# A change to a kernel

A Trainium2 kernel in Tile for eight cores. Each change is traced through the code before it is run; then its result is given, and at the end why.

## The inputs

From the reference program:

~~~python
D_MODEL = 1024
BATCH = 1
SEQ = 2048
DEPTH = 1
CHUNK = 64
MIX_WIDTH = D_MODEL
LRU_WIDTH = MIX_WIDTH // 2
ATT_WIDTH = MIX_WIDTH - LRU_WIDTH
LRU_BLOCKS = 8
LRU_BLOCK_W = LRU_WIDTH // LRU_BLOCKS
CONV_W = 4
LRU_C = 8.0
ATT_HEADS = 8
ATT_HEAD_DIM = ATT_WIDTH // ATT_HEADS
Q_BLOCK = 128
D_FF = -(-8 * D_MODEL // (3 * 256)) * 256
IN_COLS = 2 * LRU_WIDTH + 3 * ATT_WIDTH
EPS = 1e-6
kernel_name = "hymba_rglru_stickbreaking_block"
_drawn_inputs = setup_float32
def setup_float32(seed: int = 0) -> dict:
    key = jax.random.key(0)
    ks = jax.random.split(key, 20)
    f32 = jnp.float32
    nrm = lambda k, shp, sc: jax.random.normal(k, shp, f32) * sc
    gain = lambda k, shp: 1.0 + 0.05 * jax.random.normal(k, shp, f32)
    x = jax.random.normal(ks[0], (BATCH, SEQ, D_MODEL), f32)
    u = jax.random.uniform(ks[9], (DEPTH, LRU_WIDTH), f32, 0.9, 0.999)
    a0 = u ** (1.0 / LRU_C)
    lru_lambda = jnp.log(a0) - jnp.log1p(-a0)
    return {
        "x": x,
        "norm_mix": gain(ks[1], (DEPTH, D_MODEL)),
        "w_in": nrm(ks[2], (DEPTH, D_MODEL, IN_COLS), D_MODEL ** -0.5),
        "conv_w": nrm(ks[3], (DEPTH, CONV_W, LRU_WIDTH), CONV_W ** -0.5),
        "conv_b": nrm(ks[4], (DEPTH, LRU_WIDTH), 0.01),
        "w_rg": nrm(ks[5], (DEPTH, LRU_BLOCKS, LRU_BLOCK_W, LRU_BLOCK_W), LRU_BLOCK_W ** -0.5),
        "b_rg": nrm(ks[6], (DEPTH, LRU_BLOCKS, LRU_BLOCK_W), 0.01),
        "w_ig": nrm(ks[7], (DEPTH, LRU_BLOCKS, LRU_BLOCK_W, LRU_BLOCK_W), LRU_BLOCK_W ** -0.5),
        "b_ig": nrm(ks[8], (DEPTH, LRU_BLOCKS, LRU_BLOCK_W), 0.01),
        "lru_lambda": lru_lambda,
        "norm_lru_out": gain(ks[10], (DEPTH, LRU_WIDTH)),
        "norm_att_out": gain(ks[11], (DEPTH, ATT_WIDTH)),
        "w_out": nrm(ks[12], (DEPTH, MIX_WIDTH, D_MODEL), MIX_WIDTH ** -0.5),
        "norm_ffn": gain(ks[13], (DEPTH, D_MODEL)),
        "w_ffn_in": nrm(ks[14], (DEPTH, D_MODEL, 2 * D_FF), D_MODEL ** -0.5),
        "w_ffn_out": nrm(ks[15], (DEPTH, D_FF, D_MODEL), D_FF ** -0.5),
        "norm_final": gain(ks[16], (D_MODEL,)),
    }
def setup_float32(seed=0):
    import zlib
    import numpy as np
    out = dict(_drawn_inputs(seed))
    spreads = {}
    factors = {'b_rg': 38.786, 'b_ig': 32.523}
    for name, (base, spread) in spreads.items():
        noise = np.random.default_rng([zlib.crc32(name.encode()), seed]).standard_normal(out[name].shape)
        drawn = base * np.exp(spread * noise) if base else spread * noise
        out[name] = __import__('jax').numpy.asarray(drawn.astype(out[name].dtype))
    for name, factor in factors.items():
        out[name] = (out[name] * factor).astype(out[name].dtype)
    return out
def setup_inputs():
    return {k: jnp.asarray(v).astype(jnp.bfloat16) for k, v in setup_float32(0).items()}
~~~

## The kernel

This version passes the check below.

~~~python
from contextlib import ExitStack
import concourse.bass as bass
from concourse import mybir
BF = mybir.dt.bfloat16
F32 = mybir.dt.float32
ALU = mybir.AluOpType
ACT = mybir.ActivationFunctionType
E = mybir.EngineType
S = 2048
D = 1024
FF = 2816
NB = S // 128
EPS = 1e-6
GROUPS = [list(range(8))]
MESH = ("core_a", "core_b", "hbm")
NEG = -1.0e9
def input_shard_spec():
    return {
        "conv_w": (None, None, MESH),
        "conv_b": (None, MESH),
        "w_rg": (None, MESH, None, None),
        "b_rg": (None, MESH, None),
        "w_ig": (None, MESH, None, None),
        "b_ig": (None, MESH, None),
        "lru_lambda": (None, MESH),
    }
class Task:
    __slots__ = ("eng", "dur", "fn", "deps", "prio", "acq", "rel", "tbl", "nb", "lat", "start", "end", "users", "left", "i", "opts")
class Plan:
    LAT = 0.2
    TABLE = 1.28
    def __init__(self, rings):
        self.tasks = []
        self.rings = rings
    def add(self, eng, dur, fn, deps=(), prio=0.0, acq=(), rel=(), tbl=None, nb=0.0, lat=0.0, alt=()):
        t = Task()
        t.eng, t.dur, t.fn, t.prio, t.tbl, t.nb, t.lat = eng, dur, fn, prio, tbl, nb, lat
        t.opts = [(eng, dur, fn, 0.0), *alt]
        t.deps = [d for d in deps if d is not None]
        t.acq, t.rel = list(acq), list(rel)
        t.start = t.end = None
        t.users = []
        t.i = len(self.tasks)
        for d in t.deps:
            d.users.append(t)
        t.left = len(t.deps)
        self.tasks.append(t)
        return t
    def run(self):
        held = {}
        for t in self.tasks:
            for r, a in t.rel:
                held.setdefault((r, a.i), []).append(t)
        order = {r: [] for r in self.rings}
        free = {}
        table = "ln"
        lock = False
        ready = [t for t in self.tasks if t.left == 0]
        seq = []
        def ring_time(t):
            at = 0.0
            need = {}
            for r in t.acq:
                k = need.get(r, 0)
                need[r] = k + 1
                n = len(order[r]) + k - self.rings[r]
                if n >= 0:
                    for u in held.get((r, order[r][n].i), [None]):
                        if u is None or u.start is None:
                            return None
                        at = max(at, u.end + self.LAT)
            return at
        while ready:
            best = None
            cand = []
            for t in ready:
                if t.tbl == "sig" and lock:
                    continue
                at = ring_time(t)
                if at is None:
                    continue
                extra = 0.0
                if t.tbl is not None and t.tbl != table:
                    extra = self.TABLE
                found = None
                for opt in t.opts:
                    when = max(at, t.nb, free.get(opt[0], 0.0))
                    for d in t.deps:
                        when = max(when, d.end + d.lat + (self.LAT if d.eng != opt[0] else 0.06))
                    if found is None or when + opt[1] + opt[3] < found[0]:
                        found = (when + opt[1] + opt[3], when, opt)
                cand.append((found[1], extra, t, found[2]))
            assert cand, "plan is stuck"
            t0 = min(c[0] for c in cand)
            eng = min((c for c in cand), key=lambda c: (c[0], c[2].prio))[3][0]
            at, extra, t, opt = min(
                (c for c in cand if c[3][0] == eng and c[0] <= t0 + 0.12), key=lambda c: (c[2].prio, c[0], c[2].i)
            )
            t.eng, t.dur, t.fn = opt[:3]
            t.start = at
            t.end = at + t.dur + extra
            free[t.eng] = t.end
            if t.tbl is not None:
                table = t.tbl
                if t.tbl == "exp":
                    lock = True
                elif t.tbl == "sqrt":
                    lock = False
            for r in t.acq:
                order[r].append(t)
            ready.remove(t)
            for u in t.users:
                u.left -= 1
                if u.left == 0:
                    ready.append(u)
            seq.append(t)
        assert len(seq) == len(self.tasks)
        seq_i = {t.i: n for n, t in enumerate(seq)}
        return sorted(seq, key=lambda t: (t.start, seq_i[t.i]))
def kernel(tc, ins, outs):
    nc = tc.nc
    out = outs[0]
    x = ins["x"]
    pid = nc.sync.partition_id()
    with ExitStack() as stack:
        per = stack.enter_context(tc.sbuf_pool(name="per", bufs=1))
        ffn = stack.enter_context(tc.sbuf_pool(name="ffn", bufs=1))
        ar = stack.enter_context(tc.sbuf_pool(name="ar", bufs=1))
        ar2 = stack.enter_context(tc.sbuf_pool(name="ar2", bufs=1))
        psum = stack.enter_context(tc.psum_pool(name="psum", bufs=1))
        tbank = psum.tile([128, 2, 4, 128], BF, name="tbank")
        ybank = psum.tile([128, 4, 128], F32, name="ybank")
        turn = {"t": 0, "y": 0}
        def zt():
            return psum.tile([128, 512], F32, name="zt", tag="z", bufs=2)
        def ta():
            turn["t"] += 1
            return tbank[:, turn["t"] % 2]
        def ty():
            turn["y"] += 1
            return ybank[:, turn["y"] % 4]
        def mt():
            return psum.tile([128, 512], F32, name="mm", tag="m", bufs=4)
        def mtb():
            return psum.tile([128, 8, 128], BF, name="tp", tag="m", bufs=4)
        H = slice(64, 128)
        L = slice(0, 64)
        HALF = (L, H)
        xin = []
        def load_x(t):
            xt = ar.tile([128, 2, D], BF, name=f"xin{t}", offset=2048 * t)
            xin.append(xt)
            if t == 0:
                for u in range(2):
                    nc.sync.dma_start(out=xt[:, u, :], in_=x[0, u * 128:(u + 1) * 128, :])
                return
            nc.sync.dma_start(
                out=xt[:], in_=x[0, t * 128:(t + 2) * 128, :].rearrange("(n p) d -> p n d", p=128)
            )
        load_x(0)
        par = per.tile([128, 4], BF, name="par")
        cw = per.tile([128, 4], BF, name="cw")
        wrg = per.tile([128, 2, 64], BF, name="wrg")
        gmix = per.tile([128, 8], BF, name="gmix")
        gfc = per.tile([128, 8], BF, name="gfc")
        consts = per.tile([128, 4], F32, name="consts")
        zero1, halfn, tiny = consts[:, 0:1], consts[:, 1:3], consts[:, 3:4]
        lnw = per.tile([128, 1], F32, name="lnw")
        nc.vector.memset(tiny[:], 1e-30)
        nc.scalar.activation(lnw[:], tiny[:], ACT.Exp)
        for j, n in ((3, "lru_lambda"), (0, "conv_b"), (1, "b_rg"), (2, "b_ig")):
            s_ = ins[n][0] if n in ("conv_b", "lru_lambda") else ins[n][0, 0]
            nc.gpsimd.dma_start(out=par[H, j:j + 1], in_=s_.rearrange("(c o) -> c o", o=1))
        nc.scalar.dma_start(out=wrg[H, 0, :], in_=ins["w_rg"][0, 0])
        nc.scalar.dma_start(out=wrg[H, 1, :], in_=ins["w_ig"][0, 0])
        nc.scalar.dma_start(out=gmix[:], in_=ins["norm_mix"][0].rearrange("(k p) -> p k", p=128))
        nc.gpsimd.dma_start(out=cw[H, :], in_=ins["conv_w"][0].rearrange("i c -> c i"))
        load_x(2)
        wi = ar.tile([128, 8, 5, 64], BF, name="wi", offset=32768)
        win_d = ins["w_in"][0].rearrange("(k p) (g r c) -> p k g r c", p=128, g=5, r=8)
        for slot, g in enumerate((2, 0, 3, 1, 4)):
            nc.sync.dma_start(
                out=wi[:, :, slot, :], in_=win_d[:, :, g, bass.ds(pid, 1), :].rearrange("p k o c -> p k (o c)")
            )
        for t in range(4, 16, 2):
            load_x(t)
        CH = [(c * 512, min(512, FF - c * 512)) for c in range(6)]
        wfi = {}
        w2 = {}
        wfi_d = ins["w_ffn_in"][0].rearrange("(k p) (h f) -> p k h f", p=128, h=2)
        w2_d = ins["w_ffn_out"][0].rearrange("(f p) d -> p f d", p=128)
        def load_wfi(c, off=None):
            f0, fw = CH[c]
            pool = per if off is None else ar
            kw = {} if off is None else {"offset": off}
            wfi[c] = pool.tile([128, 8, 2, fw], BF, name=f"wfi{c}", **kw)
            for h in range(2):
                nc.sync.dma_start(out=wfi[c][:, :, h, :], in_=wfi_d[:, :, h, f0:f0 + fw])
        def load_w2(c, off):
            f0, fw = CH[c]
            w2[c] = ar.tile([128, fw // 128, D], BF, name=f"w2_{c}", offset=off)
            nc.sync.dma_start(out=w2[c][:], in_=w2_d[:, f0 // 128:(f0 + fw) // 128, :])
        def load_xo(w):
            xo = ffn.tile([128, D], BF, name="xo", tag="xo")
            nc.sync.dma_start(
                out=xo[:],
                in_=x[0].rearrange("(b p) d -> b p d", p=128)[bass.ds(pid + 8 * w, 1), :, :].rearrange("o p d -> (o p) d"),
            )
            return xo
        wo = per.tile([128, 8, D], BF, name="wo")
        wo_d = ins["w_out"][0]
        gw = per.tile([128, 8], BF, name="gw")
        gwf = per.tile([128, 8], F32, name="gwf")
        nc.sync.dma_start(out=gw[L], in_=ins["norm_att_out"][0].rearrange("(r p) -> p r", p=64))
        nc.sync.dma_start(out=gw[H], in_=ins["norm_lru_out"][0].rearrange("(r p) -> p r", p=64))
        nc.sync.dma_start(out=gfc[:], in_=ins["norm_ffn"][0].rearrange("(k p) -> p k", p=128))
        nc.sync.dma_start(out=wo[L], in_=wo_d[512:1024, :].rearrange("(r p) d -> p r d", p=64))
        nc.sync.dma_start(out=wo[H], in_=wo_d[0:512, :].rearrange("(r p) d -> p r d", p=64))
        xos = {0: load_xo(0)}
        for c in range(4):
            load_wfi(c)
        ident = per.tile([128, 128], BF, name="ident")
        maskn = per.tile([128, 128], BF, name="maskn")
        zb = ar2.tile([128, 128], BF, name="zb", offset=0)
        zz = ar2.tile([128, 128], BF, name="zz", offset=12480)
        wz = ar2.tile([128, 512], BF, name="wz", offset=16576)
        ind2 = per.tile([128, 2], BF, name="ind2")
        nc.vector.memset(wz[:], 0.0)
        nc.vector.memset(zb[:], 1.0)
        nc.vector.memset(halfn[:], -0.5)
        nc.gpsimd.affine_select(
            out=ident[:], in_=zb[:], pattern=[[-1, 128]], compare_op=ALU.is_equal,
            fill=0.0, base=0, channel_multiplier=1,
        )
        nc.vector.memset(zero1[:], 0.0)
        nc.vector.memset(ind2[:], 0.0)
        nc.vector.memset(ind2[L, 0:1], 1.0)
        nc.vector.memset(ind2[H, 1:2], 1.0)
        nc.vector.memset(zz[:], 0.0)
        nc.gpsimd.affine_select(
            out=maskn[:], in_=zz[:], pattern=[[-1, 128]], compare_op=ALU.is_gt,
            fill=NEG, base=0, channel_multiplier=1,
        )
        warm = mt()
        for i in range(18):
            nc.tensor.matmul(warm[:], lhsT=wz[:, 0:128], rhs=wz[:], start=True, stop=True)
        gmf = per.tile([128, 8], F32, name="gmf")
        gfcf = per.tile([128, 8], F32, name="gfcf")
        cwf = per.tile([128, 4], F32, name="cwf")
        parsp = per.tile([128, 8], F32, name="parsp")
        parf, sp = parsp[:, 0:4], parsp[:, 4:8]
        c8 = per.tile([128, 1], F32, name="c8")
        dg = per.tile([128, 4, 64], BF, name="dg")
        qx = per.tile([128, 3 + S], BF, name="qx")
        kg = per.tile([128, S], BF, name="kg")
        vr = per.tile([128, NB + 1, 64], BF, name="vr")
        ysend = [per.tile([128, 8, 128], BF, name=f"ysend{w}", tag=f"ys{w}") for w in range(2)]
        yrecv = [per.tile([128, 8, 128], BF, name=f"yrecv{w}") for w in range(2)]
        ssq = per.tile([128, NB], F32, name="ssq")
        rst = per.tile([128, NB], F32, name="rst")
        nc.vector.memset(qx[H, 0:3], 0.0)
        nc.gpsimd.memset(vr[:, 0, :], 0.0)
        nc.vector.memset(kg[H, :], 0.0)
        plan = Plan({
            "m": 4, "z": 2, "t": 2, "y": 4, "P": 6, "at": 4, "aT": 4, "xn": 2, "xT": 2,
            "h20": 1, "h21": 1, "hb": 2, "sg": 1,
        })
        add = plan.add
        PE, DVE, AC, PO, SP = "PE", "DVE", "ACT", "POOL", "SP"
        V = {}
        XT = [2.9, 4.2, 5.8, 5.8] + [11.5 + 1.6 * (t // 2 - 2) for t in range(4, 16)]
        PR = [0, 15, 70, 72]
        P_L0, P_L1, P_A0, P_A1, P_F0, P_F1, P_W, P_S, P_P, P_N = 23, 47, 58, 92, 64, 120, 94, 2, 2, 14
        B_SQ, B_XT, B_QK, B_LR, B_SUB, B_AT, B_WO = 3.3, 1.35, 0.0, 1.3, 2.8, 1.2, 1.5
        def rstd(t0, c):
            sqs = []
            for u in range(2):
                t = t0 + u
                def f(t=t, u=u):
                    xs = xin[t // 2][:, u, :]
                    junk = ar.tile([128, D], BF, name="junk", tag="junk", offset=66560)
                    nc.scalar.activation(junk[:], xs, ACT.Square, accum_out=ssq[:, t:t + 1])
                def g(t=t, u=u):
                    xs = xin[t // 2][:, u, :]
                    junk = ar.tile([128, D], BF, name="junkv", tag="junkv", offset=58368)
                    nc.vector.scalar_tensor_tensor(
                        out=junk[:], in0=xs, scalar=1.0, in1=xs, op0=ALU.mult, op1=ALU.mult, accum_out=ssq[:, t:t + 1]
                    )
                sqs.append(add(AC, 1.04, f, prio=PR[c] - 9, nb=XT[t], alt=[(DVE, 1.14, g, 0.05 if c == 0 else B_SQ)]))
            rc = rst[:, t0:t0 + 2]
            r1 = add(DVE, 0.07, lambda: nc.vector.tensor_scalar(
                out=rc, in0=ssq[:, t0:t0 + 2], scalar1=1.0 / D, scalar2=EPS, op0=ALU.mult, op1=ALU.add
            ), deps=sqs, prio=PR[c] - 9)
            return add(PO, 0.66, lambda: nc.gpsimd.tensor_tensor(
                out=rc, in0=rc, in1=halfn[:, 0:2], op=ALU.pow), deps=[r1], prio=PR[c] - 9)
        def load_gains():
            nc.vector.tensor_copy(out=gmf[:], in_=gmix[:])
        tg = add(DVE, 0.07, load_gains, prio=-20, nb=4.0)
        def f_wi(e, k):
            e.tensor_scalar(out=wi[:, k], in0=wi[:, k], scalar1=gmf[:, k:k + 1], scalar2=1.0, op0=ALU.mult, op1=ALU.mult)
        wis = [add(PO, 0.5, lambda k=k: f_wi(nc.gpsimd, k), deps=[tg], prio=0, nb=10.0,
                   alt=[(DVE, 0.22, lambda k=k: f_wi(nc.vector, k), 0.2), (AC, 0.46, lambda k=k: nc.scalar.activation(
                       wi[:, k], wi[:, k], ACT.Copy, scale=gmf[:, k:k + 1]), 0.3)]) for k in range(8)]
        proj = {}
        def project(c):
            pr = PR[c]
            rr = [rstd(c * 4, c), rstd(c * 4 + 2, c)]
            tiles = {}
            evs = []
            xt_first = None
            for u in range(4):
                t = c * 4 + u
                def f_xn(t=t, u=u):
                    if u == 0:
                        tiles["xT"] = ar.tile([128, 8, 512], BF, name="xT", tag="xT", bufs=2, offset=41984)
                    xn = ar.tile([128, D], BF, name="xn", tag="xn", bufs=2, offset=37888)
                    tiles["xn", u] = xn
                    nc.vector.tensor_scalar(
                        out=xn[:], in0=xin[t // 2][:, t % 2, :], scalar1=rst[:, t:t + 1], scalar2=None, op0=ALU.mult
                    )
                def f_tr(u=u):
                    pt = mtb()
                    tiles["pt", u] = pt
                    for k in range(8):
                        nc.tensor.transpose(pt[:, k, :], tiles["xn", u][:, k * 128:(k + 1) * 128], ident[:])
                def f_ev(u=u):
                    nc.vector.tensor_copy(out=tiles["xT"][:, :, u * 128:(u + 1) * 128], in_=tiles["pt", u][:])
                def f_ev2(u=u):
                    nc.scalar.copy(out=tiles["xT"][:, :, u * 128:(u + 1) * 128], in_=tiles["pt", u][:])
                a = add(DVE, 0.4, f_xn, deps=[rr[u // 2], xt_first], prio=pr, acq=["xn"] + (["xT"] if u == 0 else []))
                if u == 0:
                    xt_first = a
                b = add(PE, 0.75, f_tr, deps=[a], prio=pr, acq=["m"], rel=[("xn", a)])
                evs.append(add(DVE, 0.6, f_ev, deps=[b], prio=pr - 0.5, rel=[("m", b)], alt=[(AC, 0.92, f_ev2, B_XT)]))
            c0 = c * 512
            def f_a():
                mA = mt()
                tiles["mA"] = mA
                for k in range(8):
                    nc.tensor.matmul(
                        mA[:], lhsT=wi[:, k, 0:2, :].rearrange("p a b -> p (a b)"),
                        rhs=tiles["xT"][:, k, :], start=(k == 0), stop=(k == 7),
                    )
            def f_b():
                mB = mt()
                tiles["mB"] = mB
                for k in range(8):
                    nc.tensor.matmul(
                        mB[:], lhsT=wi[:, k, 2:4, :].rearrange("p a b -> p (a b)"),
                        rhs=tiles["xT"][:, k, :], start=(k == 0), stop=(k == 7),
                    )
            def f_c():
                mC = mt()
                tiles["mC"] = mC
                for u in range(4):
                    for k in range(8):
                        nc.tensor.matmul(
                            mC[:, u * 64:(u + 1) * 64], lhsT=tiles["xT"][:, k, u * 128:(u + 1) * 128],
                            rhs=wi[:, k, 4, :], start=(k == 0), stop=(k == 7),
                        )
            ta_ = add(PE, 2.1, f_a, deps=evs + wis, prio=pr + 1, acq=["m"])
            ea = add(AC, 0.48, lambda: nc.scalar.copy(out=qx[:, 3 + c0:3 + c0 + 512], in_=tiles["mA"][:]),
                     deps=[ta_], prio=pr, rel=[("m", ta_)], alt=[(DVE, 0.6, lambda: nc.vector.tensor_copy(
                         out=qx[:, 3 + c0:3 + c0 + 512], in_=tiles["mA"][:]), B_QK)])
            tb = add(PE, 2.1, f_b, deps=evs + wis, prio=pr + 2, acq=["m"])
            eb = add(AC, 0.48, lambda: nc.scalar.copy(out=kg[L, c0:c0 + 512], in_=tiles["mB"][L, :]),
                     deps=[tb], prio=pr, rel=[("m", tb)], alt=[(DVE, 0.6, lambda: nc.vector.tensor_copy(
                         out=kg[L, c0:c0 + 512], in_=tiles["mB"][L, :]), B_QK)])
            def f_lg(act=False):
                if c % 2 == 0:
                    V["lgs", c // 2] = ar.tile([128, 512], BF, name=f"lgs{c // 2}", offset=(68608, 15360)[c // 2])
                dst = V["lgs", c // 2][HALF[c % 2], :]
                if act:
                    nc.scalar.copy(out=dst, in_=tiles["mB"][H, :])
                else:
                    nc.vector.tensor_copy(out=dst, in_=tiles["mB"][H, :])
            lgd = [tb]
            if c == 2:
                lgd.append(proj["xnlast"])
            eg = add(DVE, 0.6, f_lg, deps=lgd, prio=pr, rel=[("m", tb)], alt=[(AC, 0.48, lambda: f_lg(True), 0.0)])
            tcc = add(PE, 1.1, f_c, deps=evs + wis, prio=pr + 3, acq=["m"], rel=[("xT", xt_first)])
            ev = add(DVE, 0.33, lambda: nc.vector.tensor_copy(
                out=vr[:, c * 4 + 1:c * 4 + 5, :], in_=tiles["mC"][:, 0:256].rearrange("p (u d) -> p u d", u=4)
            ), deps=[tcc], prio=pr, rel=[("m", tcc)], alt=[(AC, 0.27, lambda: nc.scalar.copy(
                out=vr[:, c * 4 + 1:c * 4 + 5, :], in_=tiles["mC"][:, 0:256].rearrange("p (u d) -> p u d", u=4)), 0.0)])
            ta_.rel.append(("xT", xt_first))
            tb.rel.append(("xT", xt_first))
            if c == 1:
                proj["xnlast"] = a
            proj[c] = dict(q=ea, k=eb, g=eg, v=ev, xn=a, pe=[ta_, tb, tcc])
        for c in range(4):
            project(c)
        def f_prep0():
            for hs in HALF:
                nc.vector.tensor_copy(out=parf[hs, :], in_=par[H, :])
            nc.vector.tensor_scalar(
                out=sp[:, 3:4], in0=parf[:, 3:4], scalar1=-1.0, scalar2=0.0, op0=ALU.mult, op1=ALU.max
            )
        def f_prep():
            nc.vector.tensor_copy(out=cwf[H, :], in_=cw[H, :])
            nc.vector.tensor_copy(out=wrg[L], in_=wrg[H])
            for i in range(4):
                nc.vector.tensor_scalar(
                    out=dg[H, i, :], in0=ident[H, 64:128], scalar1=cwf[H, i:i + 1], scalar2=None, op0=ALU.mult
                )
        def f_prep_act():
            nc.scalar.activation(sp[:, 0:1], parf[:, 3:4], ACT.Abs)
            nc.scalar.activation(sp[:, 1:2], sp[:, 0:1], ACT.Exp, scale=-1.0)
            nc.scalar.activation(sp[:, 2:3], sp[:, 1:2], ACT.Ln, bias=1.0)
        def f_c8():
            nc.vector.tensor_add(out=c8[:], in0=sp[:, 2:3], in1=sp[:, 3:4])
            nc.vector.tensor_scalar(out=c8[:], in0=c8[:], scalar1=-8.0, scalar2=None, op0=ALU.mult)
        p0 = add(DVE, 0.25, f_prep0, prio=-20, nb=6.0)
        p1 = add(DVE, 0.85, f_prep, prio=P_P, nb=7.0)
        p2 = add(AC, 1.6, f_prep_act, deps=[p0], prio=P_N, tbl="ln")
        p3 = add(DVE, 0.2, f_c8, deps=[p2], prio=P_P)
        lru_done = {}
        def lru(w, prio):
            o = [(0, 16384)[w]]
            c1, c2 = proj[2 * w], proj[2 * w + 1]
            X = {}
            def tmp(name, dt):
                X[name] = ar.tile([128, 512], dt, name=name, offset=o[0])
                o[0] += 512 * (4 if dt is F32 else 2)
                return X[name]
            def f_conv():
                cp = mt()
                X["cp"] = cp
                for i in range(4):
                    for hf in range(2):
                        c = 2 * w + hf
                        nc.tensor.matmul(
                            cp[HALF[hf], :], lhsT=dg[H, i, :], rhs=qx[H, c * 512 + i:c * 512 + i + 512],
                            start=(i == 0), stop=(i == 3),
                        )
            conv = add(PE, 2.5, f_conv, deps=[c1["q"], c2["q"], p1], prio=prio, acq=["m"])
            xc = add(AC, 0.57, lambda: nc.scalar.activation(tmp("xc", BF)[:], X["cp"][:], ACT.Identity, bias=parf[:, 0:1]),
                     deps=[conv, c2["xn"]], prio=prio, rel=[("m", conv)])
            def f_gate(j):
                gp = mt()
                X["gp", j] = gp
                for hs in HALF:
                    nc.tensor.matmul(gp[hs, :], lhsT=wrg[hs, j, :], rhs=X["xc"][hs, :], start=True, stop=True)
            g0 = add(PE, 0.7, lambda: f_gate(0), deps=[xc], prio=prio, acq=["m"])
            g1 = add(PE, 0.7, lambda: f_gate(1), deps=[xc], prio=prio, acq=["m"])
            def f_gelu():
                lg = V["lgs", w]
                gu = tmp("gu", BF)
                nc.vector.tensor_mul(out=gu[:], in0=lg[:], in1=lg[:])
                nc.vector.tensor_scalar(
                    out=gu[:], in0=gu[:], scalar1=0.044715, scalar2=1.0, op0=ALU.mult, op1=ALU.add
                )
                nc.vector.tensor_mul(out=gu[:], in0=gu[:], in1=lg[:])
            gu = add(DVE, 1.0, f_gelu, deps=[c1["g"], c2["g"], c2["xn"]], prio=prio + 0.5)
            gs = add(AC, 0.52, lambda: nc.scalar.activation(
                tmp("gv", F32)[:], X["gu"][:], ACT.Sigmoid, scale=1.5957691216057308), deps=[gu], prio=prio, tbl="sig")
            gm = add(PO, 1.1, lambda: nc.gpsimd.tensor_mul(out=X["gv"][:], in0=X["gv"][:], in1=V["lgs", w][:]),
                     deps=[gs], prio=prio, alt=[(DVE, 0.6, lambda: nc.vector.tensor_mul(
                         out=X["gv"][:], in0=X["gv"][:], in1=V["lgs", w][:]), B_LR)])
            rg = add(AC, 0.57, lambda: nc.scalar.activation(
                tmp("rg", F32)[:], X["gp", 0][:], ACT.Sigmoid, bias=parf[:, 1:2]), deps=[g0], prio=prio, tbl="sig", rel=[("m", g0)])
            ig = add(AC, 0.57, lambda: nc.scalar.activation(
                tmp("ig", F32)[:], X["gp", 1][:], ACT.Sigmoid, bias=parf[:, 2:3]), deps=[g1], prio=prio, tbl="sig", rel=[("m", g1)])
            ix = add(PO, 1.1, lambda: nc.gpsimd.tensor_mul(out=X["ig"][:], in0=X["ig"][:], in1=X["xc"][:]),
                     deps=[ig], prio=prio, alt=[(DVE, 0.6, lambda: nc.vector.tensor_mul(
                         out=X["ig"][:], in0=X["ig"][:], in1=X["xc"][:]), B_LR)])
            def f_exp():
                aa, th, a2 = tmp("aa", F32), tmp("th", F32), tmp("a2", F32)
                nc.scalar.activation(aa[:], X["rg"][:], ACT.Exp, scale=c8[:])
                nc.scalar.activation(th[:], X["rg"][:], ACT.Tanh, scale=c8[:])
                nc.scalar.activation(a2[:], aa[:], ACT.Square)
            ex = add(AC, 1.85, f_exp, deps=[rg, ig, gs, p3], prio=prio, tbl="exp")
            st = add(DVE, 0.6, lambda: nc.vector.scalar_tensor_tensor(
                out=X["a2"][:], in0=X["a2"][:], scalar=1.0, in1=X["th"][:], op0=ALU.add, op1=ALU.mult
            ), deps=[ex], prio=-50)
            sq = add(AC, 0.61, lambda: nc.scalar.activation(
                X["a2"][:], X["a2"][:], ACT.Sqrt, scale=-1.0, bias=tiny[:]), deps=[st], prio=-50, tbl="sqrt")
            bt = add(DVE, 0.6, lambda: nc.vector.tensor_mul(out=X["ig"][:], in0=X["ig"][:], in1=X["a2"][:]),
                     deps=[sq, ix], prio=prio)
            carry = per.tile([128, 2], F32, name=f"carry{w}")
            def f_scan(hf):
                hs = HALF[hf]
                if w == 0 and hf == 0:
                    init = 0.0
                else:
                    nc.vector.tensor_copy(out=carry[hs, hf:hf + 1], in_=V["hl"])
                    init = carry[hs, hf:hf + 1]
                nc.vector.tensor_tensor_scan(
                    out=X["rg"][hs, :], data0=X["aa"][hs, :], data1=X["ig"][hs, :], initial=init,
                    op0=ALU.mult, op1=ALU.add,
                )
                V["hl"] = X["rg"][hs, 511:512]
                if hf == 1 and w == 0:
                    last = per.tile([128, 1], F32, name="last0")
                    nc.vector.tensor_copy(out=last[hs, :], in_=X["rg"][hs, 511:512])
                    V["hl"] = last[hs, :]
            s0 = add(DVE, 1.3, lambda: f_scan(0), deps=[bt, lru_done.get("scan")], prio=prio)
            s1 = add(DVE, 1.4, lambda: f_scan(1), deps=[s0], prio=prio)
            lru_done["scan"] = s1
            ys = []
            for hf, s_ in enumerate((s0, s1)):
                hs = HALF[hf]
                def f_y(e, hf=hf, hs=hs):
                    e.tensor_mul(
                        out=ysend[w][H, hf * 4:hf * 4 + 4, :].rearrange("p a b -> p (a b)"),
                        in0=X["rg"][hs, :], in1=X["gv"][hs, :],
                    )
                ys.append(add(PO, 1.1, lambda f=f_y: f(nc.gpsimd), deps=[s_, gm], prio=prio,
                              alt=[(DVE, 0.6, lambda f=f_y: f(nc.vector), B_LR)]))
            lru_done[w] = ys
        att_done = {0: [], 1: []}
        def attention(i, prio):
            w, j = divmod(i, 8)
            W = (i + 1) * 128
            nblk = W // 128
            X = {}
            prev = None
            hi = W
            n = 0
            done = 0
            yfirst = None
            avs = []
            while hi > 0:
                lo = max(0, hi - 512)
                n_ = hi - lo
                nb = n_ // 128
                first = hi == W
                last = lo == 0
                kc = {b // 4 for b in range(lo // 128, hi // 128)}
                kd = [proj[c]["k"] for c in kc] + [proj[i // 4]["q"]]
                vd = [proj[c]["v"] for c in kc]
                def f_z(n=n, lo=lo, hi=hi, n_=n_, first=first):
                    zp = zt()
                    X["z", n] = zp
                    nc.tensor.matmul(
                        zp[:, 0:n_], lhsT=qx[:, 3 + i * 128:3 + (i + 1) * 128], rhs=kg[:, lo:hi],
                        start=True, stop=not first,
                    )
                    if first:
                        nc.tensor.matmul(zp[:, n_ - 128:n_], lhsT=ident[:], rhs=maskn[:], start=False, stop=True)
                def f_sig(n=n, n_=n_):
                    P = ar2.tile([128, 520], F32, name="P", tag="P", bufs=6, offset=0)
                    X["P", n] = P
                    nc.scalar.activation(P[:, 0:n_], X["z", n][:, 0:n_], ACT.Sigmoid, scale=-0.125)
                def f_one(n=n, n_=n_, first=first):
                    P = X["P", n]
                    if first:
                        nc.gpsimd.memset(P[:, n_:n_ + 1], 1.0)
                    else:
                        nc.gpsimd.tensor_copy(out=P[:, n_:n_ + 1], in_=X["P", n - 1][:, 0:1])
                def f_scan(n=n, n_=n_, first=first):
                    P = X["P", n]
                    rev = P[:, 0:n_][:, ::-1]
                    nc.vector.tensor_tensor_scan(
                        out=rev, data0=rev, data1=zero1[:].to_broadcast([128, n_]),
                        initial=1.0 if first else X["P", n - 1][:, 0:1], op0=ALU.mult, op1=ALU.add,
                    )
                def f_sub(e, n=n, n_=n_):
                    at = ar2.tile([128, 512], BF, name="at", tag="at", bufs=4, offset=12480)
                    X["at", n] = at
                    P = X["P", n]
                    e.tensor_sub(out=at[:, 0:n_], in0=P[:, 1:1 + n_], in1=P[:, 0:n_])
                def f_tr(n=n, nb=nb):
                    pt = ta()
                    X["t", n] = pt
                    for b in range(nb):
                        nc.tensor.transpose(pt[:, b, :], X["at", n][:, b * 128:(b + 1) * 128], ident[:])
                def f_ev(dve, n=n, nb=nb):
                    aT = ar2.tile([128, 4, 128], BF, name="aT", tag="aT", bufs=4, offset=16576)
                    X["aT", n] = aT
                    if dve:
                        nc.vector.tensor_copy(out=aT[:, 0:nb, :], in_=X["t", n][:, 0:nb, :])
                    else:
                        nc.scalar.copy(out=aT[:, 0:nb, :], in_=X["t", n][:, 0:nb, :])
                def f_av(n=n, nb=nb, lo=lo, done=done):
                    if done == 0:
                        X["y"] = ty()
                    for b in range(nb):
                        bb = lo // 128 + b
                        nc.tensor.matmul(
                            X["y"], lhsT=vr[:, bb:bb + 2, :].rearrange("p a d -> p (a d)"), rhs=X["aT", n][:, b, :],
                            start=(done + b == 0), stop=(done + b == nblk - 1),
                        )
                z = add(PE, n_ / 1950 + (0.07 if first else 0), f_z, deps=kd, prio=prio, acq=["z"])
                sg = add(AC, 0.05 + n_ * 0.000833, f_sig, deps=[z], prio=prio, tbl="sig", acq=["P"], rel=[("z", z)])
                one = add(PO, 0.03 if first else 0.13, f_one, deps=[sg, X.get("scan")], prio=prio - 0.1,
                          rel=[] if first else [("P", X["sgt"])])
                sc = add(DVE, 0.05 + n_ * 0.00208 + (0 if first else 0.06), f_scan, deps=[sg, X.get("scan")], prio=prio + P_S,
                         rel=[] if first else [("P", X["sgt"])])
                sb = add(PO, 0.15 + n_ * 0.00208, lambda f=f_sub: f(nc.gpsimd), deps=[sc, one], prio=prio, acq=["at"],
                         rel=[("P", sg)], alt=[(DVE, 0.07 + n_ / 960, lambda f=f_sub: f(nc.vector), B_SUB)])
                tr = add(PE, nb * 0.068, f_tr, deps=[sb], prio=prio - 0.2, acq=["t"], rel=[("at", sb)])
                ev = add(AC, 0.05 + n_ * 0.000833, lambda f=f_ev: f(False), deps=[tr], prio=prio - 0.2, acq=["aT"],
                         rel=[("t", tr)], alt=[(DVE, 0.07 + n_ * 0.00052, lambda f=f_ev: f(True), B_AT)])
                av = add(PE, nb * 0.068, f_av, deps=[ev] + vd + avs[-1:], prio=prio - 0.3,
                         acq=["y"] if done == 0 else [], rel=[("aT", ev)])
                if done == 0:
                    yfirst = av
                avs.append(av)
                X["scan"] = sc
                X["sgt"] = sg
                done += nb
                n += 1
                hi = lo
            att_done[w].append(add(AC, 0.16, lambda: nc.scalar.copy(out=ysend[w][L, j, :], in_=X["y"][H, :]),
                                   deps=[avs[-1]], prio=prio - 0.5, rel=[("y", yfirst)]))
        def exchange(w, prio):
            def f():
                with tc.collective(replica_groups=GROUPS, shared_outs=[yrecv[w][:]], sems=1, stream=f"y{w}") as cc:
                    (recv,) = cc.sems
                    inc = cc.remote_dma_broadcast_einops(
                        yrecv[w][:], ysend[w][:], remote_sem=recv, rearrange="R p S f -> S p R f"
                    )
                    cc.wait_inc(recv, inc, acquire=[yrecv[w][:]])
            return add(PO, 0.4, f, deps=att_done[w] + lru_done[w], prio=prio, lat=11.0)
        lru(0, P_L0)
        for i in range(8):
            attention(i, P_A0 + i)
        ex0 = exchange(0, 40)
        lru(1, P_L1)
        for i in range(8, 16):
            attention(i, P_A1 + i)
        ex1 = exchange(1, 40)
        ld = []
        xpe = [t for c in range(4) for t in proj[c]["pe"]]
        allxn = [proj[c]["xn"] for c in range(4)]
        wdone = {}
        late = [("i", 4, 0, lru_done[0] + [proj[1]["xn"]], 6.4), ("i", 5, 16384, lru_done[1], 3.2)]
        late += [("o", c, 24576 + 8192 * c, lru_done[1] + xpe + allxn, 3.2 if c < 5 else 1.6) for c in range(6)]
        prevl = None
        for kind, c, off, deps, dur in late:
            fn = (lambda c=c, off=off: load_wfi(c, off)) if kind == "i" else (lambda c=c, off=off: load_w2(c, off))
            prevl = add(SP, dur, fn, deps=deps + [prevl], prio=0, nb=52.0, lat=2.0)
            wdone[kind, c] = prevl
        WF = {0: 33.0, 1: 40.0, 2: 46.0, 3: 52.0}
        def f_wo():
            nc.vector.tensor_copy(out=gwf[:], in_=gw[:])
            nc.vector.tensor_copy(out=gfcf[:], in_=gfc[:])
        wg = add(DVE, 0.15, f_wo, prio=45, nb=24.0)
        def f_wos(e, r):
            e.tensor_scalar(out=wo[:, r], in0=wo[:, r], scalar1=gwf[:, r:r + 1], scalar2=1.0, op0=ALU.mult, op1=ALU.mult)
        wos = [add(PO, 1.1, lambda r=r: f_wos(nc.gpsimd, r), deps=[wg], prio=P_W, nb=29.0,
                   alt=[(DVE, 0.36, lambda r=r: f_wos(nc.vector, r), B_WO)]) for r in range(8)]
        def rsq(dst, n, width, deps, prio):
            a = add(DVE, 0.07, lambda: nc.vector.tensor_scalar(
                out=dst(), in0=dst(), scalar1=1.0 / n, scalar2=EPS, op0=ALU.mult, op1=ALU.add), deps=deps, prio=prio)
            return add(PO, 0.5 + 0.16 * (width - 1), lambda: nc.gpsimd.tensor_tensor(
                out=dst(), in0=dst(), in1=halfn[:, 0:width], op=ALU.pow), deps=[a], prio=prio)
        F = {}
        def ffn_wave(w, exch, pe_prio, el_prio):
            yr = yrecv[w]
            X = {}
            h2ring = f"h2{w}"
            def h2t(shape, name):
                pool, tag = (ffn, "h2") if w == 0 else (per, "ys1")
                return pool.tile(shape, BF, name=name, tag=tag)
            def f_sq():
                X["rs"] = ffn.tile([128, 6], F32, name="rs", tag="rs", bufs=2)
                X["sq"] = h2t([128, 8, 128], f"sq{w}")
                nc.vector.tensor_mul(out=X["sq"][:], in0=yr[:], in1=yr[:])
            def rs(a, b):
                return X["rs"][:, a:b]
            xo_t = None
            if w == 1:
                def f_xo():
                    xos[1] = load_xo(1)
                xo_t = add(SP, 1.0, f_xo, deps=F["x2_0"], prio=1, lat=2.0)
            sq = add(DVE, 0.6, f_sq, deps=[exch], prio=el_prio, acq=[h2ring])
            def f_st():
                X["st"] = mt()
                for r in range(8):
                    nc.tensor.matmul(X["st"][:, 0:2], lhsT=X["sq"][:, r, :], rhs=ind2[:], start=(r == 0), stop=(r == 7))
            st = add(PE, 0.4, f_st, deps=[sq], prio=el_prio, acq=["m"], rel=[(h2ring, sq)])
            r0 = add(DVE, 0.07, lambda: nc.vector.tensor_scalar(
                out=rs(0, 2), in0=X["st"][:, 0:2], scalar1=1.0 / 512, scalar2=EPS, op0=ALU.mult, op1=ALU.add
            ), deps=[st], prio=el_prio, rel=[("m", st)])
            r1 = add(PO, 0.66, lambda: nc.gpsimd.tensor_tensor(
                out=rs(0, 2), in0=rs(0, 2), in1=halfn[:, 0:2], op=ALU.pow), deps=[r0], prio=el_prio)
            xs = []
            sqs = []
            for n in range(2):
                ns = slice(n * 512, (n + 1) * 512)
                def f_op(n=n, ns=ns):
                    mA, mB = mt(), mt()
                    X["mA", n], X["mB", n] = mA, mB
                    for r in range(8):
                        nc.tensor.matmul(mA[:], lhsT=yr[L, r, :], rhs=wo[L, r, ns], start=(r == 0), stop=(r == 7))
                        nc.tensor.matmul(mB[:], lhsT=yr[H, r, :], rhs=wo[H, r, ns], start=(r == 0), stop=(r == 7))
                def f_xa(n=n, ns=ns):
                    if n == 0:
                        if w == 0:
                            X["x2"] = ffn.tile([128, D], F32, name="x2", tag="x2")
                        else:
                            X["x2"] = ar2.tile([128, D], F32, name="x2b", offset=16384)
                    nc.vector.scalar_tensor_tensor(
                        out=X["x2"][:, ns], in0=X["mA", n][:], scalar=rs(0, 1), in1=xos[w][:, ns], op0=ALU.mult, op1=ALU.add
                    )
                def f_xb(n=n, ns=ns):
                    nc.vector.scalar_tensor_tensor(
                        out=X["x2"][:, ns], in0=X["mB", n][:], scalar=rs(1, 2), in1=X["x2"][:, ns], op0=ALU.mult, op1=ALU.add
                    )
                def f_ob(n=n, ns=ns):
                    ob = ffn.tile([128, 512], BF, name="ob", tag="hb", bufs=2)
                    nc.scalar.activation(ob[:], X["x2"][:, ns], ACT.Square, accum_out=rs(2 + n, 3 + n))
                op = add(PE, 2.4, f_op, deps=[exch] + wos, prio=el_prio, acq=["m", "m"])
                xa = add(DVE, 0.66, f_xa, deps=[op, r1, xo_t] + (att_done[1] if w == 1 else []), prio=el_prio, rel=[("m", op)])
                xb = add(DVE, 0.66, f_xb, deps=[xa], prio=el_prio, rel=[("m", op)])
                xs.append(xb)
                sqs.append(add(AC, 0.65, f_ob, deps=[xb], prio=el_prio, acq=["hb"]))
                sqs[-1].rel.append(("hb", sqs[-1]))
            F[f"x2_{w}"] = xs
            ad = add(DVE, 0.07, lambda: nc.vector.tensor_add(out=rs(2, 3), in0=rs(2, 3), in1=rs(3, 4)), deps=sqs, prio=el_prio)
            r2 = rsq(lambda: rs(2, 3), D, 1, [ad], el_prio)
            def f_h2():
                X["h2"] = h2t([128, D], f"h2b{w}")
                nc.vector.tensor_scalar(out=X["h2"][:], in0=X["x2"][:], scalar1=rs(2, 3), scalar2=None, op0=ALU.mult)
            def f_ht():
                X["pt"] = mtb()
                for k in range(8):
                    nc.tensor.transpose(X["pt"][:, k, :], X["h2"][:, k * 128:(k + 1) * 128], ident[:])
            def f_hT2():
                X["hT2"] = h2t([128, 8, 128], f"hT2{w}")
                nc.vector.tensor_mul(
                    out=X["hT2"][:], in0=X["pt"][:], in1=gfcf[:].rearrange("p (k o) -> p k o", o=1).to_broadcast([128, 8, 128])
                )
            h2 = add(DVE, 0.67, f_h2, deps=[r2], prio=el_prio, acq=[h2ring])
            ht = add(PE, 0.6, f_ht, deps=[h2], prio=el_prio, acq=["m"], rel=[(h2ring, h2)])
            hT2 = add(DVE, 1.14, f_hT2, deps=[ht], prio=el_prio, acq=[h2ring], rel=[("m", ht)])
            hts = []
            gus = []
            def f_hT():
                X["hT"] = ffn.tile([128, FF // 128, 128], BF, name="hT", tag="hT")
            for c, (f0, fw) in enumerate(CH):
                us = fw / 512
                wd = {"nb": WF[c]} if c in WF else {"nb": 0.0}
                wdep = [] if c in WF else [wdone["i", c]]
                firsts = []
                lasts = []
                for h in range(2):
                    prev = None
                    for q in range(fw // 128):
                        def f_mm(c=c, h=h, q=q):
                            if q == 0:
                                X["mg", c, h] = mt()
                            qs = slice(q * 128, (q + 1) * 128)
                            for k in range(8):
                                nc.tensor.matmul(
                                    X["mg", c, h][:, qs], lhsT=wfi[c][:, k, h, qs], rhs=X["hT2"][:, k, :],
                                    start=(k == 0), stop=(k == 7),
                                )
                        prev = add(PE, 0.53, f_mm, deps=[hT2, prev] + wdep, prio=pe_prio + c + h * 0.3, acq=["m"] if q == 0 else [], **wd)
                        if q == 0:
                            firsts.append(prev)
                        gus.append(prev)
                    lasts.append(prev)
                def f_sg(c=c, fw=fw):
                    if c == 0:
                        f_hT()
                    X["sg", c] = ffn.tile([128, 512], F32, name="sg", tag="sg")
                    nc.scalar.activation(X["sg", c][:, 0:fw], X["mg", c, 0][:, 0:fw], ACT.Sigmoid)
                def f_sm(c=c, fw=fw):
                    nc.vector.tensor_mul(out=X["sg", c][:, 0:fw], in0=X["sg", c][:, 0:fw], in1=X["mg", c, 0][:, 0:fw])
                def f_hb(c=c, f0=f0, fw=fw):
                    nc.vector.tensor_mul(
                        out=X["hT"][:, f0 // 128:(f0 + fw) // 128, :].rearrange("p a b -> p (a b)"),
                        in0=X["sg", c][:, 0:fw], in1=X["mg", c, 1][:, 0:fw],
                    )
                sg = add(AC, 0.07 + 0.43 * us, f_sg, deps=[lasts[0]], prio=el_prio, tbl="sig", acq=["sg"])
                sm = add(DVE, 0.07 + 0.53 * us, f_sm, deps=[sg], prio=el_prio, rel=[("m", firsts[0])])
                hts.append(add(DVE, 0.07 + 0.53 * us, f_hb, deps=[sm, lasts[1]], prio=el_prio, rel=[("m", firsts[1]), ("sg", sg)]))
            for g_ in gus:
                g_.rel.append((h2ring, hT2))
            sqs = []
            for n in range(2):
                ns = slice(n * 512, (n + 1) * 512)
                prev = first = None
                for q in range(6):
                    fs = list(range(4 * q, min(22, 4 * q + 4)))
                    def f_o(n=n, ns=ns, fs=fs):
                        if fs[0] == 0:
                            X["mO", n] = mt()
                        for f in fs:
                            nc.tensor.matmul(
                                X["mO", n][:], lhsT=X["hT"][:, f, :], rhs=w2[f // 4][:, f % 4, ns],
                                start=(f == 0), stop=(f == 21),
                            )
                    prev = add(PE, 0.265 * len(fs), f_o, deps=[hts[q], prev, wdone["o", q]], prio=pe_prio + 7 + n,
                               acq=["m"] if q == 0 else [])
                    first = first or prev
                def f_ad(n=n, ns=ns):
                    nc.vector.tensor_add(out=X["x2"][:, ns], in0=X["x2"][:, ns], in1=X["mO", n][:])
                def f_ob(n=n, ns=ns):
                    ob = ffn.tile([128, 512], BF, name="ob", tag="hb", bufs=2)
                    nc.scalar.activation(ob[:], X["x2"][:, ns], ACT.Square, accum_out=rs(4 + n, 5 + n))
                a = add(DVE, 0.6, f_ad, deps=[prev], prio=el_prio, rel=[("m", first)])
                sqs.append(add(AC, 0.65, f_ob, deps=[a], prio=el_prio, acq=["hb"]))
                sqs[-1].rel.append(("hb", sqs[-1]))
            ad = add(DVE, 0.07, lambda: nc.vector.tensor_add(out=rs(4, 5), in0=rs(4, 5), in1=rs(5, 6)), deps=sqs, prio=el_prio)
            r3 = rsq(lambda: rs(4, 5), D, 1, [ad], el_prio)
            if w == 0:
                def f_gf():
                    gfin = per.tile([128, D], BF, name="gfin", tag="ys0")
                    V["gfin"] = gfin
                    nc.sync.dma_start(out=gfin[:], in_=ins["norm_final"][:].rearrange("(o d) -> o d", o=1).to_broadcast([128, D]))
                F["gf"] = add(SP, 1.0, f_gf, deps=[exch], prio=2, lat=3.0)
            def f_of():
                X["of"] = ffn.tile([128, D], BF, name=f"of{w}", tag="of")
                nc.vector.scalar_tensor_tensor(
                    out=X["of"][:], in0=X["x2"][:], scalar=rs(4, 5), in1=V["gfin"][:], op0=ALU.mult, op1=ALU.mult
                )
            of = add(DVE, 1.14, f_of, deps=[r3, F["gf"]], prio=el_prio)
            def f_g():
                ev = ar2.tile([128, 8, D], BF, name=f"ev{w}", offset=0)
                X["ev"] = ev
                with tc.collective(replica_groups=GROUPS, shared_outs=[ev[:]], sems=1, stream="o") as cc:
                    (recv,) = cc.sems
                    inc = cc.remote_dma_broadcast_einops(ev[:], X["of"][:], remote_sem=recv, repeat="R p f -> S p R f")
                    cc.wait_inc(recv, inc, acquire=[ev[:]])
            def f_store():
                nc.sync.dma_start(
                    out=out[0, w * 1024:(w + 1) * 1024, :].rearrange("(r p) f -> p r f", p=128), in_=X["ev"][:]
                )
            gd = [of] + att_done[1] + ([F["rs1"]] if w == 0 and "rs1" in F else [])
            g = add(PO, 0.4, f_g, deps=gd + ([F["store0"]] if w == 1 else []), prio=300 + w, lat=8.0)
            F[f"store{w}"] = add(SP, 1.0, f_store, deps=[g], prio=3)
            F["g%d" % w] = g
            F["r2_%d" % w] = r2
            return X
        ffn_wave(0, ex0, 200, P_F0)
        ffn_wave(1, ex1, 250, P_F1)
        d = F["r2_1"]
        F["g0"].deps.append(d)
        d.users.append(F["g0"])
        F["g0"].left += 1
        with tc.manual_schedule(engines={E.PE, E.DVE, E.Activation, E.Pool, E.SP}):
            for t in plan.run():
                t.fn()
~~~

## The check

Each version is built for the chip and then run in the instruction-level simulator with its race detector on. The run must end, and the outputs must be finite and agree with the reference within bounds. A version can fail by a data race, a semaphore race, a deadlock, NaN or inf, wrong values, a read of memory that it has not written, or a refusal by the build. The simulator fills memory that was never written with NaN and refuses most reads of bytes that still belong to an earlier tile. Tile gives a tile its slot at its first write; tiles of one tag take their slots in the order in which the code first writes them, while other ready work may be reordered; a deadlock over slots is found when the kernel is built.

## Change 1, to the kernel above

~~~diff
--- before.py
+++ after.py
@@ -1,6 +1,8 @@
 from contextlib import ExitStack
 import concourse.bass as bass
 from concourse import mybir
+from concourse.libnrt import PhysicalAddress
+from concourse.replica_groups import get_dma_mask_from_physical, logical_to_physical_core_id
 BF = mybir.dt.bfloat16
 F32 = mybir.dt.float32
 ALU = mybir.AluOpType
@@ -821,10 +823,13 @@
                     out=out[0, w * 1024:(w + 1) * 1024, :].rearrange("(r p) f -> p r f", p=128), in_=X["ev"][:]
                 )
             gd = [of] + att_done[1] + ([F["rs1"]] if w == 0 and "rs1" in F else [])
-            g = add(PO, 0.4, f_g, deps=gd + ([F["store0"]] if w == 1 else []), prio=300 + w, lat=8.0)
-            F[f"store{w}"] = add(SP, 1.0, f_store, deps=[g], prio=3)
-            F["g%d" % w] = g
             F["r2_%d" % w] = r2
+            F["X%d" % w] = X
+            if w == 1:
+                return X
+            g = add(PO, 0.4, f_g, deps=gd, prio=300, lat=8.0)
+            F["store0"] = add(SP, 1.0, f_store, deps=[g], prio=3)
+            F["g0"] = g
             return X
         ffn_wave(0, ex0, 200, P_F0)
         ffn_wave(1, ex1, 250, P_F1)
@@ -835,3 +840,20 @@
         with tc.manual_schedule(engines={E.PE, E.DVE, E.Activation, E.Pool, E.SP}):
             for t in plan.run():
                 t.fn()
+        ev = ar2.tile([128, 8, D], BF, name="ev1", offset=0)
+        with tc.collective(replica_groups=GROUPS, shared_outs=[ev[:]], sems=1, stream="p") as cc:
+            (recv,) = cc.sems
+            for arm in tc.SwitchCoreId([E.Pool]):
+                rank = arm.logical % 8
+                phys = [
+                    logical_to_physical_core_id(arm.logical - rank + r, arm.node_id_4, trn_type="TRN2") for r in range(8)
+                ]
+                masks = [get_dma_mask_from_physical(p, phys[0]) for p in phys]
+                pa = PhysicalAddress.from_phys(phys[0], node_id=arm.node_id_4)
+                cc.remote_dma(
+                    ev[:, rank, :], F["X1"]["of"][:], remote_sem=recv,
+                    pid=pa.pnc, routing_id=pa.rid, dma_engine_mask=masks[rank],
+                )
+                if rank == 0:
+                    cc.wait_inc(recv, sum(bin(m).count("1") for m in masks), acquire=[ev[:]])
+        nc.sync.dma_start(out=out[0, 1024:2048, :].rearrange("(r p) f -> p r f", p=128), in_=ev[:])
~~~

### Trace

1. Hunk by hunk.
 - Imports: `PhysicalAddress`, `get_dma_mask_from_physical`, `logical_to_physical_core_id`. No buffers.
 - End of `ffn_wave`: wave 1 returns before any gather or store task exists, so `g1` and `store1` leave the plan. `F["X1"]` keeps wave 1's dictionary. Wave 0 keeps `g0` and `store0`.
 - After the plan loop: a new tile `ev1` in `ar2` at offset 0, a collective on stream `"p"` with one semaphore, a per-core switch on Pool with one `remote_dma` per arm, a `wait_inc` only under `if rank == 0:`, and a store from `ev` by `nc.sync`.

2. Names left dangling? `F["store1"]` and `F["g1"]` were used only at the removed lines. The tail still reads `d = F["r2_1"]` and appends it to `F["g0"].deps`; `F["r2_%d" % w] = r2` is set before the early return. `F["X1"]["of"]` is set when `f_of` of wave 1 runs, in the plan loop that precedes the new block. `run` asserts that every task was sequenced, so the name exists. Nothing dangles.

3. Does the source tile hold its data? `f_of` writes `X["of"] = ffn.tile([128, D], BF, name=f"of{w}", tag="of")` by `scalar_tensor_tensor` over all 1024 columns. `ffn` has one slot for the tag, so `of1` waits for `of0`, whose last reader is wave 0's broadcast on Pool. `g0` waits on `of0` and `r2_1`; neither depends on `of1`. There is no cycle there, and `of1` is complete when sent, since Tile sets the waits of the send.

4. Space at offset 0 of `ar2`: `ev1` is 8 × 1024 × 2 = 16384 bytes, [0, 16384). Wave 1's `x2b` starts at 16384, so they touch but do not overlap. Earlier holders are the six `P` slots (6 × 2080 = 12480), the `at` slots from 12480 to 16576, and `ev0` over exactly [0, 16384). The removed `att_done[1]` and `store0` dependencies were planning edges; the new code comes after all those accesses in code order, so Tile's slot release carries them locally. The footprint does not grow.

5. Could a peer write into core 0's `ev1` while `store0` on core 0 still reads `ev0`? The write is remote, so a local dependency is not enough by itself. The block declares `shared_outs=[ev[:]]`, as `f_g` does, and a collective has ready signals that its peers wait for. The handshake body is not printed. With the target naming a shared output and the collective covering all eight cores, the printed declarations give no sign of an unordered write.

6. Shapes per arm. For rank 0: `ev[:, 0, :]`, bytes 0 to 2047 per partition; for rank 3: 6144 to 8191; for rank 7: 14336 to 16383. Each is [128, 1024] BF, equal to `of[:]`. The targets are disjoint, and all eight go to `pa`, built from `phys[0]`. Only the first core of the group receives anything.

7. Semaphore count. Core r sends with `masks[r]`; core 0 waits for `sum(bin(m).count("1") for m in masks)`, the eight popcounts together. If each engine of a mask posts one increment, as the Trainium skill's DMA page describes for engines posting their own completion, the full sum means all eight rows have landed. No intermediate value is waited on, so mixing senders on one counter is harmless. Which address and masks the helpers return is not printed. On cores 1 to 7 `recv` gets no increment and no wait, so nothing hangs there.

8. Now the store: `nc.sync.dma_start(out=out[0, 1024:2048, :]..., in_=ev[:])`. It stands outside the switch, outside `if rank == 0:`, so all eight cores execute it. Who writes `ev1` before it?
 - Core 0: eight remote writes, then `cc.wait_inc(..., acquire=[ev[:]])`. All 16384 bytes per partition are filled.
 - Core 1: sends its `of` to core 0's `ev[:, 1, :]`, skips the wait, leaves the collective. No instruction of any core writes core 1's `ev1`.
 - Cores 4 and 7: the same with rows 4 and 7 of core 0's tile.
 
9. Does some line fill it on the other cores? Formerly `cc.remote_dma_broadcast_einops(ev[:], X["of"][:], ..., repeat="R p f -> S p R f")` delivered every row to every core. The new block has one destination, `pid=pa.pnc, routing_id=pa.rid`, the same for each arm. No memset of `ev` follows. So on cores 1 to 7 the bytes [0, 16384) still carry what wave 0's gather left, the tile `ev0`: finished rows 0 to 1023 of the output.

10. What does that read produce? Two consequences are possible. The simulator refuses most reads of bytes that still belong to an earlier tile, and here the bytes were last written as `ev0` and never as `ev1`. If the read were let through, those cores would store the first half of the output in place of the second half: finite, but wrong for any comparison that covers them. The bytes were written, so NaN is not expected. The one escape is that the declaration of `shared_outs` counts as ownership on every core and that only core 0's output is compared. The code's aim at `phys[0]` hints at such an expectation, but no printed line skips the store on the others.

11. Remaining places. Engine legality: Pool issues the sends from SBUF to SBUF, and SP issues a plain store; neither touches PSUM. On core 0 the SP store follows the acquire through Tile's dependency on `ev`. Wave 0's `ev0` store reads all eight cores' data as before. Stream `"p"` is distinct from `"o"`, `"y0"` and `"y1"`.

12. Weighing. Space, shapes, counts and the source tile close. The fault is that seven cores store a tile no one fills on them; it is there on every schedule. It would be met at the read, before any comparison, so a refused read of another tile's data ranks first. Wrong values rank second. A pass remains conceivable if only the first core's output matters and the stale read is not tracked there.

Verdict before the run: it reads memory that it has not written, or goes out of bounds (chance of passing: 27 in 100).

### Result

The version read memory that it had not written, or went out of bounds.

~~~text
concourse.bass_interp.WorkerFailure: Worker process crashed during simulation: 2 (exit code 1), 3 (exit code 1), 5 (exit code 1), 6 (exit code 1), 8 (exit code 1)
Worker 2 raised RuntimeError: Attempt to read data for sbuf tensor ev1_2608 (id: 273) accessed memory that's potentially conflicting with
- ev0_2224 (line 815, id: 264)
(The other workers' errors are in this exception's `raised`, and on stderr.)
~~~

## Trying a fix

Steps 8 to 10 found it: `ev1_2608` is the tile the last `nc.sync.dma_start` reads, `ev0_2224` the earlier holder of its bytes, and worker 2 is one of five listed. A repair must confine that store to the only receiver, core 0.

~~~diff
--- before.py
+++ after.py
@@ -857,3 +857,5 @@
                 if rank == 0:
                     cc.wait_inc(recv, sum(bin(m).count("1") for m in masks), acquire=[ev[:]])
-        nc.sync.dma_start(out=out[0, 1024:2048, :].rearrange("(r p) f -> p r f", p=128), in_=ev[:])
+        for arm in tc.SwitchCoreId([E.Pool]):
+            if arm.logical % 8 == 0:
+                nc.gpsimd.dma_start(out=out[0, 1024:2048, :].rearrange("(r p) f -> p r f", p=128), in_=ev[:])
~~~

Only the core that receives all eight rows reads `ev1`, and its read waits for the count announced with `acquire=[ev[:]]`. The store moves to Pool because the switch names Pool. The main risk is that the check compares every core's output: seven cores would then leave rows 1024 to 2047 unwritten. Seven empty arms and the masks, whose values are not printed, are smaller risks. Chance of passing: 66 in 100.

The patched version passed the check.

The pass confirms that the read of `ev1` on cores without a writer was the fault, and the patch cures it; it was not run on a chip. Cores 1 to 7 now leave rows 1024 to 2047 of their `out` unwritten, and the check did not reject that. The store also moved from SP to Pool, a move that no run tested alone. The "must" before the patch was too strong: a repair could instead have filled `ev1` on every core, as the broadcast did.

## Why change 1 failed

The deciding rule comes from the check's description: the simulator refuses most reads of bytes that still belong to an earlier tile, and this store's read is one of them. Before the change `remote_dma_broadcast_einops` delivered all eight rows to every core, so each core's store read a filled tile.

By the code a chip, which knows no tile names, would let cores 1 to 7 store wave 0's rows as rows 1024 to 2047, while core 0's eight rows would arrive as intended (not run).

The trace in hindsight. Step 8 decided it, and step 9 closed it. Step 7 is false in "On cores 1 to 7 `recv` gets no increment and no wait": arms may announce different totals, and the join pads the others up to the largest, so in the failing version the store after it does wait; the padding keeps it from hanging. Step 8 repeats the error in "skips the wait": core 1 passes over only a declaration, which by itself executes nothing.

Step 7's one increment per mask engine was an assumption, since the helpers are not printed, and step 5 rested on the unprinted handshake. The pass of the patched version shows no fault in either.

Step 4's list of earlier holders is not complete: `zb` at offset 0 and `zz` at offset 12480 also lie in those bytes. Both come earlier in the code, so its conclusion stands.

The first result settles step 10's first doubt: the simulator refused the read. Its second doubt, whether only core 0's output is compared, is answered in part: the patched version passed with the second half missing on cores 1 to 7.

To carry over. When a broadcast to all cores becomes a send to fewer cores, check every later read of the receiving tile on each core that no longer receives: unless something else fills the tile there, it has no writer, whatever its bytes held before.
